# A change to a kernel

A Trainium2 kernel in Tile. Each change is traced through the code before it is run; then its result is given, and at the end why.

## The inputs

From the reference program:

~~~python
D_MODEL = 1024
BATCH = 1
SEQ = 1024
DEPTH = 1
HG_HEADS = 4
HG_DK = 128
HG_DV = 128
HG_CHUNK = 64
HG_QK_WIDTH = HG_HEADS * HG_DK
HG_V_WIDTH = HG_HEADS * HG_DV
ATT_Q_HEADS = 8
ATT_KV_HEADS = 2
ATT_GROUP = ATT_Q_HEADS // ATT_KV_HEADS
ATT_HEAD_DIM = 64
ATT_Q_WIDTH = ATT_Q_HEADS * ATT_HEAD_DIM
ATT_KV_WIDTH = ATT_KV_HEADS * ATT_HEAD_DIM
WINDOW = 128
ATT_BLOCK = 128
PROJ_SIZES = (HG_QK_WIDTH, HG_QK_WIDTH, HG_V_WIDTH, HG_V_WIDTH,
              ATT_Q_WIDTH, ATT_KV_WIDTH, ATT_KV_WIDTH, D_MODEL, D_MODEL)
PROJ_WIDTH = sum(PROJ_SIZES)
N_GROUPS = 4
EXPERTS_PER_GROUP = 8
N_EXPERTS = N_GROUPS * EXPERTS_PER_GROUP
TOP_K_IN_GROUP = 2
D_EXPERT = 512
MOE_BLOCK = 256
DN_ALPHA = (2.0 * DEPTH) ** 0.25
DN_BETA = (8.0 * DEPTH) ** -0.25
LN_EPS = 1e-5
RMS_EPS = 1e-6
NEG_INF = -1e30
kernel_name = "hybrid_hgrn2_swa_hiermoe_deepnorm"
_drawn_inputs = setup_inputs
def setup_inputs(seed: int = 0) -> dict:
    key = jax.random.key(seed)
    ks = jax.random.split(key, 20)
    n = jax.random.normal
    f32 = jnp.float32
    L = DEPTH
    return {
        "x": n(ks[0], (BATCH, SEQ, D_MODEL), f32),
        "lb_logits": 0.1 * n(ks[1], (DEPTH + 1, HG_QK_WIDTH), f32),
        "w_in": n(ks[2], (L, D_MODEL, PROJ_WIDTH), f32) * D_MODEL ** -0.5,
        "hg_norm_w": 1.0 + 0.02 * n(ks[3], (L, HG_DV), f32),
        "sinks": 0.5 * n(ks[4], (L, ATT_Q_HEADS), f32),
        "w_branch_a": n(ks[5], (L, HG_V_WIDTH, D_MODEL), f32) * HG_V_WIDTH ** -0.5,
        "w_branch_b": n(ks[6], (L, ATT_Q_WIDTH, D_MODEL), f32) * ATT_Q_WIDTH ** -0.5,
        "w_out": n(ks[7], (L, D_MODEL, D_MODEL), f32) * (D_MODEL ** -0.5 * DN_BETA),
        "ln1_g": 1.0 + 0.02 * n(ks[8], (L, D_MODEL), f32),
        "ln1_b": 0.02 * n(ks[9], (L, D_MODEL), f32),
        "router_group_w": n(ks[10], (L, D_MODEL, N_GROUPS), f32) * D_MODEL ** -0.5,
        "router_group_b": 0.01 * n(ks[11], (L, N_GROUPS), f32),
        "router_expert_w": n(ks[12], (L, D_MODEL, N_EXPERTS), f32) * D_MODEL ** -0.5,
        "router_expert_b": 0.01 * n(ks[13], (L, N_EXPERTS), f32),
        "w_exp_gate": n(ks[14], (L, N_EXPERTS, D_MODEL, D_EXPERT), f32) * D_MODEL ** -0.5,
        "w_exp_up": n(ks[15], (L, N_EXPERTS, D_MODEL, D_EXPERT), f32) * D_MODEL ** -0.5,
        "w_exp_down": n(ks[16], (L, N_EXPERTS, D_EXPERT, D_MODEL), f32) * (D_EXPERT ** -0.5 * DN_BETA),
        "ln2_g": 1.0 + 0.02 * n(ks[17], (L, D_MODEL), f32),
        "ln2_b": 0.02 * n(ks[18], (L, D_MODEL), f32),
    }
def setup_inputs(seed=0):
    import zlib
    import numpy as np
    out = dict(_drawn_inputs(seed))
    spreads = {}
    factors = {'lb_logits': 7.395,
     'hg_norm_w': 22.478,
     'sinks': 19.7,
     'router_group_b': 25.445,
     'router_expert_b': 5.706,
     'ln2_g': 8.265,
     'ln2_b': 8.349}
    for name, (base, spread) in spreads.items():
        noise = np.random.default_rng([zlib.crc32(name.encode()), seed]).standard_normal(out[name].shape)
        drawn = base * np.exp(spread * noise) if base else spread * noise
        out[name] = __import__('jax').numpy.asarray(drawn.astype(out[name].dtype))
    for name, factor in factors.items():
        out[name] = (out[name] * factor).astype(out[name].dtype)
    return out
~~~

## The kernel

This version passes the check below. Parts that the changes do not touch are left out, as marked.

~~~python
import numpy as np
import concourse.bass as bass
import concourse.tile as tile
from concourse import mybir
F32 = mybir.dt.float32
F32R = mybir.dt.float32r
I32 = mybir.dt.int32
AF = mybir.ActivationFunctionType
ALU = mybir.AluOpType
AX = mybir.AxisListType
PSUM = bass.MemoryType.PSUM
DRAM = bass.MemoryType.DRAM
T = 1024
D = 1024
NE = 32
ALPHA = 2.0 ** 0.25
LN_EPS = 1e-5
RMS_EPS = 1e-6
NEG = -1e30
FAR = 2048.0
LAST = (15, 23, 31)
ORDER = tuple(e for e in range(NE) if e not in LAST) + LAST
LEVELS = (64, 32, 16, 8, 4, 2, 1)
def constants():
    r = np.arange(128)[:, None]
    c = np.arange(128)[None, :]
    parts = {}
    parts["ident"] = (r == c)
    parts["le"] = (r <= c)
    parts["lt"] = (r < c)
    parts["gt"] = (r > c)
    parts["ones"] = np.ones((128, 128))
    parts["slot"] = np.tile(np.arange(128)[None, :], (128, 1))
    parts["low"] = np.tile(np.arange(32)[None, :] - 64, (128, 1))
    parts["group"] = np.tile(np.arange(32)[None, :] // 8 - 64, (128, 1))
    parts["tok"] = np.arange(8)[None, :] * 128 + r - FAR
    for h in LEVELS[2:]:
        parts[f"lev{h}"] = (r // (2 * h) == c // (2 * h)) & (r % (2 * h) < h) & (c % (2 * h) >= h)
    slope = 2.0 ** -(np.arange(8) + 1.0)
    dist = np.mod(r - c, 128)
    parts["alibi"] = np.concatenate([-slope[2 * i + par] * dist for par in range(2) for i in range(4)], axis=1)
    where, at, arrays = {}, 0, []
    for k, a in parts.items():
        a = np.asarray(a, np.float32)
        where[k] = (at, at + a.shape[1])
        at += a.shape[1]
        arrays.append(a)
    return np.ascontiguousarray(np.concatenate(arrays, axis=1)), where
CONST, WHERE = constants()
NCORE = WHERE["tok"][1]
class Builder:
    S2 = {"ob", "as", "aph", "apl", "ach", "acl", "oT", "hq", "hk", "hl", "hv", "hg", "hkd", "hkT", "hqb", "hst", "hE", "hS", "hsq", "ho",
          "rxT", "rlT", "hh", "hth", "htl"}
    NQ = 36
    NX = 9
    NRAW = 29
    LA = 3
    def __init__(self, tc, aps):
        self.tc, self.nc, self.a = tc, tc.nc, aps
    def tile(self, shape, dt, tag, bufs, name=None):
        name = name or tag
        if tag in self.S2:
            tag, bufs = "s2", self.n2
        pool = self.base if tag in ("q4", "st2", "base") else self.sb
        if tag == "base":
            tag = name
        return pool.tile(list(shape), dt, name=name, tag=tag, bufs=bufs)
    def q4(self, shape, dt=F32, name="q4"):
        return self.tile(shape, dt, "q4", self.NQ, name)
    def st2(self, shape=(128, 512)):
        return self.tile(shape, F32, "st2", 4)
    def bank(self, tag, shape=(128, 512)):
        return self.ps.tile(list(shape), F32, name=tag, tag=tag, bufs=self.banks[tag])
    def split(self, hi, lo, src, eng=None):
        self.nc.scalar.copy(hi, src)
        (eng or self.nc.vector).tensor_sub(lo, src, hi.bitcast(F32))
    def mm3(self, out, lh, ll, rh, rl, start, stop):
        mm = self.nc.tensor.matmul
        mm(out, lh, rh, start=start, stop=False)
        mm(out, lh, rl, start=False, stop=False)
        mm(out, ll, rh, start=False, stop=stop)
    def c(self, name):
        lo, hi = WHERE[name]
        return self.const[:, lo:hi]
    def warm(self, n):
        if n:
            ps = self.bank("mm")
            for _ in range(n):
                self.nc.tensor.matmul(ps[:, 0:128], self.c("ident"), self.c("ident"), start=True, stop=True)
    WARM = {63: 11, 65: 5, 66: 14, 67: 5}
    def pe_order(self):
        return self.tc.manual_schedule(engines={mybir.EngineType.PE})
    def all_order(self):
        e = mybir.EngineType
        return self.tc.manual_schedule(engines={e.PE, e.Activation, e.DVE, e.Pool, e.SP})
    def x4(self, shape=(128, D), dt=F32, name="x4"):
        return self.tile(shape, dt, "x4", self.NX, name)
    def setup(self):
        nc, a = self.nc, self.a
        nc.scalar.preload_act_table_set("natural_log_exp_and_others")
        self.const = self.tile([128, NCORE], F32, "base", 1, "const")
        self.mhalf = self.tile([128, 8], F32, "base", 1, "mhalf")
        nc.vector.memset(self.mhalf, -0.5)
        dr = self.dr
        self.x1d = dr.tile([T, D], F32, name="x1d")
        self.zd = dr.tile([T, D], F32, name="zd")
        self.oad = dr.tile([4, 128, T], F32, name="oad")
        self.obd = dr.tile([4, 128, T], F32, name="obd")
        self.gated = dr.tile([16, 128, T], F32, name="gated")
        self.hq = dr.tile([128, 4, T], F32, name="hqd")
        self.hk = dr.tile([128, 4, T], F32, name="hkd")
        self.hl = dr.tile([128, 4, T], F32, name="hld")
        self.hv = dr.tile([T, 512], F32, name="hvd")
        self.hg = dr.tile([T, 512], F32, name="hgd")
        self.tab = dr.tile([128, 64], F32, name="tab")
    def setup_more(self):
        nc, a = self.nc, self.a
        nc.sync.dma_start(self.const, a["const"][:, 0:NCORE])
        lo, hi = WHERE["alibi"]
        self.alibi = self.tile([128, hi - lo], F32, "alibi", 1)
        nc.sync.dma_start(self.alibi, a["const"][:, lo:hi])
        self.sink = self.tile([128, 8], F32, "sink", 1)
        nc.sync.dma_start(self.sink, a["sinks"].partition_broadcast(128))
        self.negc = self.tile([128, 1], F32, "negc", 1)
        nc.vector.memset(self.negc, NEG)
    def load_x(self, half, j):
        raw = self.q4([128, 2, 512], name="xr")
        self.nc.sync.dma_start(raw, self.a["xt"][half, j])
        return raw
    def split_x(self, half, raws):
        self.xh.append([])
        self.xl.append([])
        for raw in raws:
            h, l = self.q4([128, 2, 512], F32R, "xh"), self.q4([128, 2, 512], F32R, "xl")
            self.split(h, l, raw)
            self.xh[half].append(h)
            self.xl[half].append(l)
            yield
    def xT(self, k, t0, n):
        half, o = t0 // 512, t0 % 512
        return self.xh[half][k // 2][:, k % 2, o:o + n], self.xl[half][k // 2][:, k % 2, o:o + n]
    def wload(self, c0):
        return [self.wload_half(c0, q) for q in range(2)]
    def wload_half(self, c0, q):
        raw = self.q4([128, 4, 256], name=f"wr{c0}")
        self.nc.sync.dma_start(raw, self.a["w_in"][c0 // 256, q])
        return raw
    def wsplit(self, raws):
        return [self.wsplit_half(raw) for raw in raws]
    def wsplit_half(self, raw):
        h = self.q4([128, 4, 256], F32R, "wh")
        l = self.q4([128, 4, 256], F32R, "wl")
        self.split(h, l, raw)
        return h, l
    def proj_T(self, w, ct, half):
        ps = self.bank("mm")
        s = slice(ct * 128, ct * 128 + 128)
        for k in range(8):
            h, l = w[k // 4]
            xh, xl = self.xT(k, half * 512, 512)
            self.mm3(ps, h[:, k % 4, s], l[:, k % 4, s], xh, xl, k == 0, k == 7)
            yield 0.64
        return ps
    def proj_t(self, w, pair):
        ps = self.bank("mm", (128, 2, 256))
        for i in range(2):
            for k in range(8):
                h, l = w[k // 4]
                xh, xl = self.xT(k, (2 * pair + i) * 128, 128)
                self.mm3(ps[:, i], xh, xl, h[:, k % 4], l[:, k % 4], k == 0, k == 7)
                yield 0.32
        return ps
    @staticmethod
    def run(gen):
        while True:
            try:
                next(gen)
            except StopIteration as e:
                return e.value
    @staticmethod
    def weave(main, filler, total, start=0.0):
        fed, t = 0.0, 0.0
        for i, fn in enumerate(main):
            while t is not None and fed < start + i * (total - start) / len(main):
                t = next(filler, None)
                fed += t or 0.0
            fn()
        while t is not None:
            t = next(filler, None)
    def att_proj(self):
# ... lines 191 to 201 left out
        self.aq = [self.q4([128, 4, 256], name=f"aq{i}") for i in range(4)]
        def keep(ps, ch, ct, half):
            for b in range(2):
                nc.scalar.activation(self.aq[2 * half + b][:, 2 * ch + ct], ps[:, 256 * b:256 * b + 256], AF.Copy, scale=0.125)
        def query(w, ch, half):
            for ct in range(2):
                keep(self.run(self.proj_T(w, ct, half)), ch, ct, half)
        def first():
            w, xs = [], self.split_x(0, x0)
# ... lines 211 to 218 left out
            for ct, gen in enumerate(gens):
                keep(self.run(gen), 0, ct, 0)
            return w
        w = first()
# ... lines 223 to 230 left out
        self.av = self.tile([128, 8, 2, 2, 64], F32R, "av", 1)
        self.ksh = self.tile([128, 2, 2, 128], F32R, "ksh", 1)
        self.ksl = self.tile([128, 2, 2, 128], F32R, "ksl", 1)
        vts = []
        for half in range(2):
            s = slice(half * 512, half * 512 + 512)
            ps = self.run(self.proj_T(w, 0, half))
            nc.scalar.copy(self.ak[:, s], ps)
# ... lines 239 to 248 left out
    def attention(self):
        nc = self.nc
        lo, hi = slice(0, 64), slice(64, 128)
        V = {}
        def prep(n):
            o = (n % 2) * 128
            q = self.aq[n // 2]
            qs = self.tile([128, 2, 4, 128], F32R, "aqs", 2)
# ... lines 257 to 260 left out
            cs = n % 2
            kb = slice(n * 128, n * 128 + 128)
            for g, own, other in ((0, lo, hi), (1, hi, lo)):
                nc.scalar.copy(self.ksh[own, g, cs], self.ak[own, kb])
# ... lines 265 to 268 left out
        def scores(n, g):
# ... lines 270 to 272 left out
            for i in range(4):
                ks = slice(0, 2) if n else slice(cs, cs + 1)
                nc.tensor.matmul(sc[:, i, ks], qs[:, g, i], self.ksh[:, i // 2, ks], start=True, stop=False)
                nc.tensor.matmul(sc[:, i, ks], qs[:, g, i], self.ksl[:, i // 2, ks], start=False, stop=True)
            s = self.tile([128, 4, 128], F32, "as", 2)
            for b in range(2):
                nc.scalar.copy(s[:, 2 * b:2 * b + 2], sc[:, 2 * b:2 * b + 2, cs])
            mask = self.c("lt").bitcast(I32)[:, None, :]
            if n:
                for b in range(2):
                    nc.vector.copy_predicated(s[:, 2 * b:2 * b + 2], mask.to_broadcast([128, 2, 128]), sc[:, 2 * b:2 * b + 2, pv])
            else:
                nc.vector.copy_predicated(s, mask.to_broadcast([128, 4, 128]), self.negc[:, :, None].to_broadcast([128, 4, 128]))
            if g == 1 and n < 7:
                prep(n + 1)
            nc.vector.tensor_add(s, s, self.alibi[:, 512 * g:512 * g + 512].rearrange("p (h k) -> p h k", h=4))
            m = self.tile([128, 4], F32, "am", 2)
            nc.vector.tensor_reduce(m, s, axis=AX.X, op=ALU.max)
            nc.vector.tensor_tensor(m, m, self.sink[:, g::2], op=ALU.max)
            sk = self.tile([128, 4], F32, "ask", 2)
            nc.vector.tensor_sub(sk, self.sink[:, g::2], m)
            nm = self.tile([128, 4], F32, "anm", 2)
            nc.vector.tensor_scalar(nm, m, -1.0, None, op0=ALU.mult)
            nc.scalar.activation(sk, sk, AF.Exp)
            den = self.tile([128, 4], F32, "ad", 2)
# ... lines 298 to 300 left out
            nc.vector.reciprocal(den, den)
            nc.vector.tensor_mul(s, s, den[:, :, None].to_broadcast([128, 4, 128]))
            V["s", n, g] = s
        def turn(n, g):
# ... lines 305 to 308 left out
            parts = [self.tile([128, 4, 128], F32R, nm, 2) for nm in ("aph", "apl")]
            self.split(*parts, pt)
            V["p", n, g] = [(n, parts)]
            if n:
                le, gt = (self.c(nm)[:, None, :].to_broadcast([128, 4, 128]) for nm in ("le", "gt"))
                own = [self.tile([128, 4, 128], F32R, nm, 2) for nm in ("ach", "acl")]
                for p, to in zip(parts, own):
                    nc.vector.tensor_mul(to, p.bitcast(F32), le)
                    nc.gpsimd.tensor_mul(p, p.bitcast(F32), gt)
                V["p", n, g] = [(n, own), (n - 1, parts)]
        def values(n, g):
            o_ps = self.bank("pa", (128, 4, 128))
            todo = [(b, p) for b, parts in V.pop(("p", n, g)) for p in parts]
            for j in range(2):
                for k, (b, p) in enumerate(todo):
                    nc.tensor.matmul(o_ps[:, 2 * j:2 * j + 2], self.av[:, b, j], p[:, 2 * j:2 * j + 2],
                                     start=k == 0, stop=k == len(todo) - 1)
            if g == 0:
                V["o", n] = self.tile([128, 4, 128], F32, "oT", 3)
            o = V["o", n][hi if g else lo]
            low = self.tile([128, 4, 128], F32, "ob", 2)[lo]
            nc.scalar.copy(low, o_ps[hi])
            nc.vector.tensor_add(o, o_ps[lo], low)
            if g:
                self.store_T(V.pop(("o", n)), self.obd, n)
        prep(0)
        groups = []
        for n in range(8):
            for g in range(2):
                at = 8 * n + 4 * g
                groups += [(at, lambda n=n, g=g: scores(n, g)), (at + 5.5, lambda n=n, g=g: turn(n, g)),
                           (at + 10.6, lambda n=n, g=g: values(n, g))]
        return [fn for _, fn in sorted(groups, key=lambda t: t[0])]
    def out_T(self, src, dst, n, tag):
        nc = self.nc
        ps = self.bank(tag, (128, 4, 128))
        for k in range(4):
            nc.tensor.transpose(ps[:, k], src[:, k * 128:k * 128 + 128], self.c("ident"))
        t = self.tile([128, 4, 128], F32, "oT", 3)
        nc.scalar.copy(t, ps)
        self.store_T(t, dst, n)
    def store_T(self, t, dst, n):
        self.nc.sync.dma_start(dst.rearrange("k p t -> p k t")[:, :, n * 128:n * 128 + 128], t)
    def hg_consts(self):
        nc, a = self.nc, self.a
        l = self.tile([128, 2, 4], F32, "lbl", 1)
        nc.sync.dma_start(l, a["lb"].rearrange("n (h p) -> p n h", p=128))
        m = self.tile([128, 4], F32, "lbm", 1)
        self.tc.keep_in_program_order(nc.vector.tensor_tensor(m, l[:, 0], l[:, 1], op=ALU.max))
        nc.vector.tensor_sub(l, l, m[:, None, :].to_broadcast([128, 2, 4]))
        nc.scalar.activation(l, l, AF.Exp)
        nc.vector.tensor_add(m, l[:, 0], l[:, 1])
        nc.vector.reciprocal(m, m)
        self.lb = self.tile([128, 4], F32, "lb", 1)
        self.om = self.tile([128, 4], F32, "om", 1)
        nc.vector.tensor_mul(self.lb, l[:, 0], m)
        nc.vector.tensor_scalar(self.om, self.lb, -1.0, 1.0, op0=ALU.mult, op1=ALU.add)
        self.nw = self.tile([128, 128], F32, "base", 1, "nw")
        nc.sync.dma_start(self.nw, a["norm_w"].partition_broadcast(128))
    def stream(self):
        plan = [(self.forget, 512), (self.forget, 768), (self.query, 0), (self.query, 256), (self.value, 1024), (self.value, 1280),
                (self.gate, 1536), (self.gate, 1792), None] + [(self.branch_gate, 2816 + 256 * i) for i in range(8)]
        cols = [p[1] for p in plan if p]
        raws = [self.wload(cols.pop(0)), self.wload(cols.pop(0))]
        w = self.wsplit(raws.pop(0))
        for p in plan:
            if p is None:
                yield None
                continue
            gen = p[0](p[1], w)
            yield next(gen)
            w = self.wsplit(raws.pop(0)) if raws else None
            if cols:
                raws.append(self.wload(cols.pop(0)))
            yield from gen
    def token_rows(self, d, pair, c0):
        return d.rearrange("(n p) c -> p n c", p=128)[:, 2 * pair:2 * pair + 2, c0:c0 + 256]
    def forget(self, c0, w):
        nc = self.nc
        for half in range(2):
            for ct in range(2):
                hd = (c0 - 512) // 128 + ct
                ts = slice(half * 512, half * 512 + 512)
                ps = yield from self.proj_T(w, ct, half)
                e = self.st2()
                nc.scalar.activation(e, ps, AF.Exp, scale=-1.0)
                nc.scalar.activation(e, e, AF.Ln, bias=1.0)
                nc.scalar.activation(e, e, AF.Exp, scale=-1.0)
                nc.vector.tensor_scalar(e, e, self.om[:, hd:hd + 1], self.lb[:, hd:hd + 1], op0=ALU.mult, op1=ALU.add)
                lf = self.st2()
                nc.scalar.activation(lf, e, AF.Ln)
                nc.vector.tensor_scalar(e, e, -1.0, 1.0, op0=ALU.mult, op1=ALU.add)
                nc.sync.dma_start(self.hk[:, hd, ts], e)
                nc.sync.dma_start(self.hl[:, hd, ts], lf)
    def query(self, c0, w):
        for half in range(2):
            for ct in range(2):
                ps = yield from self.proj_T(w, ct, half)
                e = self.silu(ps, (128, 512))
                self.nc.sync.dma_start(self.hq[:, c0 // 128 + ct, half * 512:half * 512 + 512], e)
    def value(self, c0, w):
        for pair in range(4):
            ps = yield from self.proj_t(w, pair)
            e = self.st2((128, 2, 256))
            self.nc.scalar.copy(e, ps)
            self.nc.sync.dma_start(self.token_rows(self.hv, pair, c0 - 1024), e)
    def gate(self, c0, w):
        for pair in range(4):
            ps = yield from self.proj_t(w, pair)
            e = self.silu(ps, (128, 2, 256))
            ev = e.rearrange("p i (h v) -> p (i h) v", v=128)
            self.nc.vector.tensor_mul(ev, ev, self.nw[:, None, :].to_broadcast([128, 4, 128]))
            self.nc.sync.dma_start(self.token_rows(self.hg, pair, c0 - 1536), e)
    def branch_gate(self, c0, w):
        nc = self.nc
        for ct in range(2):
            for half in range(2):
                ps = yield from self.proj_T(w, ct, half)
                e = self.st2()
                nc.scalar.activation(e, ps, AF.Tanh, scale=0.5)
                nc.vector.tensor_scalar(e, e, 0.5, 0.5, op0=ALU.mult, op1=ALU.add)
                nc.sync.dma_start(self.gated[(c0 - 2816) // 128 + ct, :, half * 512:half * 512 + 512], e)
    def silu(self, ps, shape):
        nc = self.nc
        e = self.st2(shape)
        nc.scalar.activation(e, ps, AF.Tanh, scale=0.5)
        nc.vector.tensor_scalar(e, e, 0.5, 0.5, op0=ALU.mult, op1=ALU.add)
        nc.vector.tensor_mul(e, e, ps)
        return e
    def hgrn(self):
        nc = self.nc
        mm = nc.tensor.matmul
        V = {}
        lo, hi = WHERE[f"lev{LEVELS[2]}"][0], WHERE["lev1"][1]
        lev = self.tile([128, hi - lo], F32, "lev", 1)
        nc.sync.dma_start(lev, self.a["const"][:, lo:hi])
        def mask(name):
            m = self.c("ident") if name == 0 else lev[:, WHERE[f"lev{name}"][0] - lo:WHERE[f"lev{name}"][1] - lo]
            return m.bitcast(I32)[:, None, :].to_broadcast([128, 4, 128])
        def load(n):
            t0 = slice(n * 128, n * 128 + 128)
            for nm, src in (("hl", self.hl[:, :, t0]), ("hk", self.hk[:, :, t0]), ("hq", self.hq[:, :, t0]),
                            ("hv", self.hv[t0].rearrange("p (h k) -> p h k", h=4)),
                            ("hg", self.hg[t0].rearrange("p (h k) -> p h k", h=4))):
                V[nm, n] = self.tile([128, 4, 128], F32, nm, 2)
                nc.sync.dma_start(V[nm, n], src)
        def prep_diag(n):
            V["st", n] = self.tile([128, 4, 128], F32, "hst", 1)
            nc.gpsimd.memset(V["st", n], 0.0)
        def diag(n):
            pp = self.bank("pb", (128, 4, 128))
            for hd in range(4):
                mm(pp[:, hd], V["hk", n][:, hd], V["hq", n][:, hd], start=True, stop=True)
            nc.vector.copy_predicated(V["st", n], mask(0), pp)
        def prep_level(n, h):
            q, kT, b = V["hq", n], V["hk", n], V["hl", n]
            ns = 4 * (64 // h)
            def view(t):
                return t.rearrange("p h (s two x) -> p (h s) two x", two=2, x=h)
            e = self.tile([128, 4, 128], F32, "hE", 2)
            ev, bv, qv, kv = view(e), view(b), view(q), view(kT)
            ref = bv[:, :, 0, h - 1:h].to_broadcast([128, ns, h])
            nc.scalar.activation(ev[:, :, 1], bv[:, :, 1], AF.Exp)
            if h > 1:
                nc.vector.tensor_sub(ev[:, :, 0], ref, bv[:, :, 0])
                nc.scalar.activation(ev[:, :, 0], ev[:, :, 0], AF.Exp)
                nc.vector.tensor_mul(ev[:, :, 0], ev[:, :, 0], kv[:, :, 0])
            else:
                nc.gpsimd.tensor_copy(ev[:, :, 0], kv[:, :, 0])
            nc.vector.tensor_mul(ev[:, :, 1], ev[:, :, 1], qv[:, :, 1])
            nc.vector.tensor_add(bv[:, :, 1], bv[:, :, 1], ref)
            V["e", n, h] = e
        def level(n, h):
            e, st = V.pop(("e", n, h)), V["st", n]
            pp = self.bank("pb", (128, 4, 128))
            for hd in range(4):
                if h == 64:
                    mm(pp[0:64, hd, 64:128], e[:, hd, 0:64], e[:, hd, 64:128], start=True, stop=True)
                elif h == 32:
                    mm(pp[0:32, hd, 32:64], e[:, hd, 0:32], e[:, hd, 32:64], start=True, stop=True)
                    mm(pp[64:96, hd, 96:128], e[:, hd, 64:96], e[:, hd, 96:128], start=True, stop=True)
                else:
                    mm(pp[:, hd], e[:, hd], e[:, hd], start=True, stop=True)
            if h == 64:
                nc.scalar.copy(st[0:64, :, 64:128], pp[0:64, :, 64:128])
            elif h == 32:
                nc.scalar.copy(st[0:32, :, 32:64], pp[0:32, :, 32:64])
                nc.scalar.copy(st[64:96, :, 96:128], pp[64:96, :, 96:128])
            else:
                nc.vector.copy_predicated(st, mask(h), pp)
        def prep_decay(n):
            b = V["hl", n]
            kdT = self.tile([128, 4, 128], F32, "hkT", 1)
            for hd in range(4):
                nc.scalar.activation(kdT[:, hd], b[:, hd], AF.Exp, scale=-1.0, bias=b[:, hd, 127:128])
            nc.vector.tensor_mul(kdT, kdT, V["hk", n])
            qb = self.tile([128, 4, 128], F32, "hqb", 1)
            nc.scalar.activation(qb, b, AF.Exp)
            ebl = self.tile([128, 4], F32, "hebl", 2)
            nc.gpsimd.tensor_copy(ebl, qb[:, :, 127])
            nc.vector.tensor_mul(qb, qb, V["hq", n])
            V["d", n] = kdT, qb, ebl
        def decay(n):
            kdT, _, _ = V["d", n]
            kp = self.bank("pb", (128, 4, 128))
            for hd in range(4):
                nc.tensor.transpose(kp[:, hd], kdT[:, hd], self.c("ident"))
            kd = self.tile([128, 4, 128], F32, "hkd", 1)
            nc.scalar.copy(kd, kp)
            V["kd", n] = kd
        def state(n):
            kd, v, ebl = V.pop(("kd", n)), V["hv", n], V["d", n][2]
            sp = self.bank("pb", (128, 4, 128))
            for hd in range(4):
                mm(sp[:, hd], kd[:, hd], v[:, hd], start=True, stop=True)
            S = self.tile([128, 4, 128], F32, "hS", 2)
            if n == 0:
                nc.scalar.copy(S, sp)
            else:
                for hd in range(4):
                    nc.vector.scalar_tensor_tensor(S[:, hd], V["S", n - 1][:, hd], ebl[:, hd:hd + 1], sp[:, hd],
                                                   op0=ALU.mult, op1=ALU.add)
            V["S", n] = S
        def output(n):
            st, v, qb, gt = V.pop(("st", n)), V["hv", n], V["d", n][1], V["hg", n]
            op = self.bank("pb", (128, 4, 128))
            for hd in range(4):
                mm(op[:, hd], st[:, hd], v[:, hd], start=True, stop=n == 0)
                if n:
                    mm(op[:, hd], qb[:, hd], V["S", n - 1][:, hd], start=False, stop=True)
            sq = self.tile([128, 4, 128], F32, "hsq", 1)
            nc.scalar.activation(sq, op, AF.Square)
            ss = self.tile([128, 4], F32, "hss", 2)
            nc.vector.tensor_reduce(ss, sq, axis=AX.X, op=ALU.add)
            self.rsqrt(ss, 1.0 / 128, RMS_EPS)
            o = self.tile([128, 4, 128], F32, "ho", 2)
            for hd in range(4):
                nc.vector.scalar_tensor_tensor(o[:, hd], op[:, hd], ss[:, hd:hd + 1], gt[:, hd], op0=ALU.mult, op1=ALU.mult)
            V["o", n] = o
        def out(n):
            self.out_T(V.pop(("o", n)).rearrange("p h d -> p (h d)"), self.oad, n, "pb")
        none = lambda: None
        groups = []
        for n in range(8):
            at = 11 * n
            groups.append((at, lambda n=n: prep_diag(n), lambda n=n: diag(n)))
            for i, h in enumerate(reversed(LEVELS)):
                pre = lambda n=n, h=h: prep_level(n, h)
                if i == 3 and n < 7:
                    pre = lambda n=n, h=h: (load(n + 1), prep_level(n, h))
                groups.append((at + 1 + i, pre, lambda n=n, h=h: level(n, h)))
            groups.append((at + 8, lambda n=n: prep_decay(n), lambda n=n: decay(n)))
            groups.append((at + 10.5, none, lambda n=n: state(n)))
            groups.append((at + 9.6, none, lambda n=n: output(n)))
            groups.append((at + 13.5, none, lambda n=n: out(n)))
        groups.sort(key=lambda t: t[0])
        load(0)
        ahead = 2
        for _, pre, _ in groups[:ahead]:
            pre()
        def group(i):
            if i + ahead < len(groups):
                groups[i + ahead][1]()
            groups[i][2]()
        return [lambda i=i: group(i) for i in range(len(groups))]
    def rsqrt(self, ap, scale, eps):
        nc = self.nc
        nc.vector.tensor_scalar(ap, ap, scale, eps, op0=ALU.mult, op1=ALU.add)
        nc.gpsimd.tensor_tensor(ap, ap, self.mhalf[:, 0:ap.shape[1]], op=ALU.pow)
    def mixing_loads(self):
        nc = self.nc
        self.stages, self.late_stages = {}, {}
        self.wab, self.ot, self.gates = {}, {}, {}
        wv = [self.a[nm].rearrange("(k p) c -> p k c", p=128) for nm in ("w_a", "w_b")]
        def load_wab(jt, when):
            raw = self.q4([128, 2, 4, 128], name="wab")
            for i in range(2):
                nc.sync.dma_start(raw[:, i], wv[i][:, :, jt * 128:jt * 128 + 128])
            self.at(2 * when, lambda: self.halves(self.wab, jt, raw), True)
        def load_o(b, half, nm, j):
            raw = self.q4([128, 2, 512], name=f"o{nm}")
            d = self.obd if nm == "b" else self.oad
            nc.sync.dma_start(raw, d.rearrange("k p t -> p k t")[:, 2 * j:2 * j + 2, half * 512:half * 512 + 512])
            self.at(2 * b + 2, lambda: self.halves(self.ot, (nm, j), raw))
        def load_gates(half, jt):
            self.gates[jt] = []
            for b in range(2):
                g = self.st2()
                nc.sync.dma_start(g, self.gated[8 * b + jt, :, half * 512:half * 512 + 512])
                self.gates[jt].append(g)
        return load_wab, load_o, load_gates
    def at(self, b, fn, first=False):
        d = self.stages.setdefault(b, [])
        d.insert(0 if first else len(d), fn)
    def halves(self, dst, key, raw, eng=None):
        h, l = self.q4(raw.shape, F32R, "h"), self.q4(raw.shape, F32R, "l")
        self.split(h, l, raw, eng)
        dst[key] = h, l
    def mixing_start(self):
        load_wab, load_o, load_gates = self.loads = self.mixing_loads()
        def first():
            for j in range(4):
                load_o(-2, 0, "ba"[j // 2], j % 2)
        def second():
            for fn in self.stages.pop(-2):
                fn()
            for jt in range(2):
                load_wab(jt, -1)
            load_gates(0, 0)
        def third():
            for fn in self.stages.pop(-2):
                fn()
            load_wab(2, 1)
        return first, second, third
    def mixing(self):
        nc = self.nc
        g1, b1 = self.x4(name="ln1_g"), self.x4(name="ln1_b")
        self.wr = self.tile([128, 8, 36], F32, "wr", 1)
        self.br = self.tile([36, 1], F32, "br", 1)
        def constants():
            for t, name in ((g1, "ln1_g"), (b1, "ln1_b")):
                nc.sync.dma_start(t, self.a[name].partition_broadcast(128))
            nc.sync.dma_start(self.wr, self.a["w_r"].rearrange("(k p) c -> p k c", p=128))
            nc.sync.dma_start(self.br, self.a["b_r"][:, None])
        self.asum = None
        self.table = self.bank("tb", (128, 64))
        self.pa = self.bank("pa")
        self.rank = self.tile([128, 8, 2], F32, "rank", 1)
        self.eid = self.tile([128, 8, 2], F32, "eid", 1)
        self.wt = self.tile([128, 8, 2], F32, "wt", 1)
        wov = self.a["w_out"].rearrange("(k p) c -> p k c", p=128)
        wo, xr, mg, u, before = {}, {}, {}, {}, {}
        wab, ot, gates, stages, halves = self.wab, self.ot, self.gates, self.stages, self.halves
        load_wab, load_o, load_gates = self.loads
        def at(d, b, fn):
            d.setdefault(b, []).append(fn)
        def load_wo(b, p):
            raw = self.q4([128, 2, 512], name="wo")
            c, kp = p // 4, p % 4
            nc.sync.dma_start(raw, wov[:, 2 * kp:2 * kp + 2, c * 512:c * 512 + 512])
            self.at(2 * b + 2, lambda: halves(wo, p, raw, nc.gpsimd))
        def load_xr(i):
            xr[i] = self.x4(name="xr")
            nc.sync.dma_start(xr[i], self.a["x"][i * 128:i * 128 + 128, :])
        def branch(half, jt):
            pss = []
            h, l = wab.pop(jt)
            for b, nm in enumerate("ab"):
                ps = self.bank("mm")
                for k in range(4):
                    oh, ol = ot[nm, k // 2]
# ... lines 660 to 665 left out
            def post():
                ga, gb = gates.pop(jt)
                nc.vector.tensor_mul(ga, ga, pss[0])
                nc.vector.tensor_mul(gb, gb, pss[1])
                nc.vector.tensor_add(ga, ga, gb)
                mh, ml = mg[jt // 2]
                self.split(mh[:, jt % 2], ml[:, jt % 2], ga)
            return post
        def project(b, i, c):
            ps = self.bank("mm")
            s = slice((i % 4) * 128, (i % 4) * 128 + 128)
            for k in range(8):
                h, l = mg[k // 2]
# ... lines 679 to 682 left out
            if c == 0:
                u[i] = self.x4(name="u"), self.tile([128, 2, 6], F32, "lst", 2)
            def post():
                t, st = u[i]
                cs = slice(c * 512, c * 512 + 512)
                nc.vector.scalar_tensor_tensor(t[:, cs], xr[i][:, cs], ALPHA, ps, op0=ALU.mult, op1=ALU.add)
                nc.vector.bn_stats(st[:, c], t[:, cs])
                if c == 1:
                    mv = self.stats(st, LN_EPS)
                    self.at(2 * b + 2, lambda: norm(2 * b + 2, i, t, mv), True)
            return post
        def norm(b, i, t, mv):
# ... lines 695 to 706 left out
        def store(i, t):
            for d in (self.x1d, self.zd):
                nc.sync.dma_start(d[i * 128:i * 128 + 128, :], t)
# ... lines 710 to 733 left out
        while tick < 2 * len(main) or stages or self.late_stages:
# ... lines 735 to 753 left out
            if tick >= 2 * len(main) - 1:
                for _ in range(4 if tick < 2 * len(main) + 1 else 2):
                    self.fetch(True)
    def stats(self, st, eps):
        mv = self.tile([128, 2], F32, "lmv", 2)
        self.nc.vector.bn_aggr(mv, st)
        self.rsqrt(mv[:, 1:2], 1.0, eps)
        return mv
    def scale(self, t, mv, g, b, c):
        stt = self.nc.vector.scalar_tensor_tensor
        cs = slice(c * 512, c * 512 + 512)
        stt(t[:, cs], t[:, cs], mv[:, 0:1], g[:, cs], op0=ALU.subtract, op1=ALU.mult)
        stt(t[:, cs], t[:, cs], mv[:, 1:2], b[:, cs], op0=ALU.mult, op1=ALU.add)
    def bcast(self, name, tag):
        t = self.x4(name=name)
        self.nc.sync.dma_start(t, self.a[name].partition_broadcast(128))
        return t
    def small(self, n, nm, bufs=1):
        return self.tile([128] + (list(n) if isinstance(n, tuple) else [n]), F32, "r" + nm, bufs)
    BATCHES = ((0, 1), (4, 5, 6, 10, 14)), ((2, 3), (4, 5, 6, 10, 14)), ((4, 5), (2, 3, 4, 6, 7)), ((6, 7), (1, 2, 2, 3, 4))
    def router(self, batch):
        nc, vec, t = self.nc, self.nc.vector, self.small
        V = {}
        low = self.c("low")
        n = len(batch)
        lT = self.tile([36, n, 128], F32, "rlT", 1)
        def turn(i, x1):
            V["xT", i] = []
            for j in range(2):
                ps = self.bank("pb", (128, 4, 128))
                for k in range(4):
                    nc.tensor.transpose(ps[:, k], x1[:, (4 * j + k) * 128:(4 * j + k + 1) * 128], self.c("ident"))
                xT = self.tile([128, 4, 128], F32, "rxT", 2)
                nc.scalar.copy(xT, ps)
                V["xT", i].append(xT)
        def logits(i, _):
            lg = self.pa[0:36, 0:128]
            for j, xT in enumerate(V.pop(("xT", i))):
                for k in range(4):
                    nc.tensor.matmul(lg, self.wr[:, 4 * j + k], xT[:, k], start=j + k == 0, stop=j == 1 and k == 3)
            nc.scalar.activation(lT[:, i - batch[0]], lg, AF.Identity, bias=self.br)
        def first_max(vals, w, nm, ix):
            mx = t((n, 1), nm + "m")
            vec.tensor_reduce(mx, vals, axis=AX.X, op=ALU.max)
            c = t((n, w), nm + "c")
            for k in range(n):
                vec.scalar_tensor_tensor(c[:, k], vals[:, k], mx[:, k], low[:, 0:w], op0=ALU.is_ge, op1=ALU.mult)
            vec.tensor_reduce(ix, c, axis=AX.X, op=ALU.min)
            return mx
        def choose():
# ... lines 804 to 810 left out
            for k in range(n):
                vec.tensor_scalar(em[:, k], self.c("group"), gi[:, k], -3.0e38, op0=ALU.not_equal, op1=ALU.mult)
            vec.tensor_sub(ge, gl, gm.to_broadcast([128, n, 4]))
            nc.scalar.activation(ge, ge, AF.Exp)
            vec.tensor_add(em, em, el)
# ... lines 816 to 839 left out
        def place():
# ... lines 841 to 843 left out
            for k in range(n):
                nc.tensor.matmul(rk[:, k], self.c("lt"), asg[:, k], start=True, stop=sums[k] is None)
                if sums[k] is not None:
                    nc.tensor.matmul(rk[:, k], self.c("ones"), sums[k], start=False, stop=True)
            wt = self.wt[:, b0:b0 + n]
            pay = self.x4([128, n, 2, 2, 32], F32, "rpay")
# ... lines 850 to 868 left out
        def enter():
            at, pay = V["t"]
            for k in range(n):
                for j in range(2):
                    nc.tensor.matmul(self.table, at[:, k, j], pay[:, k, j].rearrange("p c e -> p (c e)"),
                                     start=batch[k] + j == 0, stop=batch[k] == 7 and j == 1)
        return turn, logits, choose, place, enter
    def slots(self):
# ... lines 877 to 880 left out
        self.gi = self.tile([128, 32], I32, "base", 1, "gi")
        self.tw = self.tile([128, 32], F32, "base", 1, "tw")
# ... lines 883 to 886 left out
        self.V = {}
        for i in range(self.LA):
            self.halve(i)
        cn = self.pa[:, 416:448]
        nc.tensor.matmul(cn, self.c("ones"), self.asum, start=True, stop=True)
        mx = self.tile([128, 1], F32, "cmx", 1)
        nc.vector.tensor_reduce(mx, cn, axis=AX.X, op=ALU.max)
        self.most = self.tile([128, 1], I32, "base", 1, "cmi")
        nc.vector.tensor_copy(self.most, mx)
        self.warm(20)
    def column(self, t, e):
        x = ORDER[e]
        return t[:, x:x + 1]
    def gather(self, e):
        if e < NE:
            self.gather_rows(self.xg[e % 2], self.x1d, e)
    def gather_rows(self, to, rows, e):
        self.nc.gpsimd.indirect_dma_start(to, None, rows, bass.IndirectOffsetOnAxis(ap=self.column(self.gi, e), axis=0),
                                          bounds_check=T - 1, oob_is_err=False)
    def accumulate(self, idx, y):
        self.nc.gpsimd.indirect_dma_start(self.zd, bass.IndirectOffsetOnAxis(ap=idx, axis=0), y, None,
                                          bounds_check=T - 1, oob_is_err=False, compute_op=ALU.add)
    def first_pieces(self):
        self.pieces = []
        def gu(e):
            self.pieces.extend((e, m, kp) for m in ("w_g", "w_u") for kp in range(4))
        def d(e):
            self.pieces.extend((e, "w_d", k) for k in range(4))
# ... lines 915 to 921 left out
    def whole(self, e, m):
        return self.pieces.index((e, m, 0)) >= self.first_whole
# ... lines 924 to 939 left out
    DEEP = 8
    def after(self, ins, other, why="order"):
        D_ = mybir.DependencyInfo(mybir.DependencyClass.Sync, mybir.DependencyReason.DATA)
        self.tc.add_manual_dep(getattr(ins, "ins", ins), getattr(other, "ins", other).name, D_, reason=why)
# ... lines 944 to 954 left out
        def post():
            whole = self.whole(e, "w_g")
            xh = self.x4([128, 8, 128], F32 if whole else F32R, "xh")
            xl = None if whole else self.x4([128, 8, 128], F32R, "xl")
            for j, ps in enumerate(pss):
                if whole:
                    nc.scalar.copy(xh[:, 4 * j:4 * j + 4], ps)
                else:
                    self.split(xh[:, 4 * j:4 * j + 4], xl[:, 4 * j:4 * j + 4], ps)
            self.V["x", e] = xh, xl
            self.gather(e + 2)
        return post
    def turn_h(self, e):
# ... lines 968 to 972 left out
        def post():
            if self.whole(e, "w_d"):
                th, tl = self.tile([128, 4, 128], F32, "hth", 2), None
                nc.scalar.copy(th, ps)
            else:
                th = self.tile([128, 4, 128], F32R, "hth", 2)
                tl = self.tile([128, 4, 128], F32R, "htl", 2)
                self.split(th, tl, ps)
            self.V["hT", e] = th, tl
        return post
    def product(self, out, xh, xl, h, l, start, stop):
        if l is None:
            self.nc.tensor.matmul(out, xh, h, start=start, stop=stop)
        else:
            self.mm3(out, xh, xl, h, l, start, stop)
    def piece(self, e, m, k):
        nc = self.nc
        part = lambda t, *i: None if t is None else t[(slice(None),) + i]
        if m == "w_d":
            th, tl = self.V["hT", e]
            if k == 0:
                self.V["d", e] = self.bank("mm"), self.bank("mm")
            if e == NE - 1:
                if k < 3:
# ... lines 997 to 1000 left out
            for c, j in todo:
                h, l = self.V["w", e, m, j]
                cs = slice(512 * c, 512 * c + 512)
                self.product(self.V["d", e][c], th[:, j], part(tl, j), h[:, 0, cs], part(l, 0, cs), j == 0, j == 3)
            return (lambda: self.result(e)) if k == 3 else None
        h, l = self.V.pop(("w", e, m, k))
        if k == 0:
            self.V[m, e] = self.bank("mm")
        ps = self.V[m, e]
        xh, xl = self.V["x", e]
# ... lines 1011 to 1014 left out
        def post():
            if m == "w_g":
                hh = self.tile([128, 512], F32, "hh", 2)
                nc.scalar.activation(hh, ps, AF.Silu)
                self.V["h", e] = hh
            else:
                hh = self.V["h", e]
                nc.vector.tensor_mul(hh, hh, ps)
        return post
    def result(self, e):
        nc = self.nc
        pss = self.V.pop(("d", e))
        tw = self.column(self.tw, e)
        if e >= NE - len(LAST):
            self.finish(e, pss, tw)
            return
        y = self.x4(name="y")
        for j, ps in enumerate(pss):
            nc.scalar.activation(y[:, j * 512:j * 512 + 512], ps, AF.Copy, scale=tw)
        self.accumulate(self.column(self.gi, e), y)
    def halve(self, i):
        if i >= len(self.pieces):
            return
        e, m, k = self.pieces[i]
        raw = self.raws.pop(i)
        if i >= self.first_whole:
            self.V["w", e, m, k] = raw, None
            return
        h = self.q4(raw.shape, F32R, name="eh")
        l = self.q4(raw.shape, F32R, name="el")
        self.split(h, l, raw)
        self.V["w", e, m, k] = h, l
    def step(self, at, fn):
        self.steps.setdefault(int(at), []).append(fn)
# ... lines 1049 to 1054 left out
        def turn(i, fn):
            post = fn()
            self.step(i + 1, post)
# ... lines 1058 to 1080 left out
    def final(self, first):
        nc = self.nc
        self.zs, self.zf, self.stores = [], {}, []
        def constants():
            self.g2 = self.bcast("ln2_g", "x4")
            self.b2 = self.bcast("ln2_b", "x4")
        def load(i):
            z = self.q4([128, D], name="z")
            nc.sync.dma_start(z, self.zd[i * 128:i * 128 + 128, :])
            self.zs.append(z)
        def rows(e):
            self.zf[e] = self.q4([128, D], name="zf")
            self.gather_rows(self.zf[e], self.zd, e)
        def sums(i):
            s = self.tile([128, 1], F32, "fs", 3)
            nc.scalar.activation(self.q4([128, D], name="w"), self.zs[i], AF.Copy, accum_out=s)
            return s
        def store(i):
            self.stores.append(nc.sync.dma_start(self.a["out"][i * 128:i * 128 + 128, :], self.zs[i]))
# ... lines 1100 to 1106 left out
    def norm2(self, z, s, then):
        nc, vec = self.nc, self.nc.vector
        m, v = self.tile([128, 1], F32, "fm", 3), self.tile([128, 1], F32, "fv", 3)
# ... lines 1110 to 1113 left out
        def square():
            nc.scalar.activation(self.q4([128, D], name="w"), z, AF.Square, bias=m, accum_out=v)
        def gain():
            self.rsqrt(v, 1.0 / D, LN_EPS / ALPHA ** 2)
            vec.scalar_tensor_tensor(z, z, m, self.g2, op0=ALU.add, op1=ALU.mult)
        def shift():
            vec.scalar_tensor_tensor(z, z, v, self.b2, op0=ALU.mult, op1=ALU.add)
            then()
# ... lines 1122 to 1124 left out
    def finish(self, e, pss, tw):
        nc = self.nc
        z, s = self.zf[e], self.tile([128, 2], F32, "fs2", 3)
        for j, ps in enumerate(pss):
            c = slice(j * 512, j * 512 + 512)
            nc.vector.scalar_tensor_tensor(z[:, c], ps, tw, z[:, c], op0=ALU.mult, op1=ALU.add, accum_out=s[:, j:j + 1])
        def write():
            ins = nc.gpsimd.indirect_dma_start(self.a["out"], bass.IndirectOffsetOnAxis(ap=self.column(self.gi, e), axis=0), z, None,
                                               bounds_check=T - 1, oob_is_err=False)
            for other in self.stores:
                self.after(ins, other)
        self.norm2(z, s, lambda: self.step(max(self.stored, self.now), write) if self.now < self.stored else write())
    def overflow(self):
        tc, nc = self.tc, self.nc
        rv = nc.values_load(self.most[0:1, 0:1], min_val=0, max_val=T, skip_runtime_bounds_check_because="counts of T tokens")
        with tc.If(rv > 128):
            with tc.For_i(128, rv, 128):
                self.next_places()
                with tc.For_i(0, NE, 1) as e:
                    self.more(e)
# ... lines 1145 to 1162 left out
    def more(self, e):
        nc = self.nc
        tb = self.tile([128, 2, 1], F32, "otb", 1)
        nc.sync.dma_start(tb, self.tab.rearrange("p (c e) -> p c e", c=2)[:, :, bass.ds(e, 1)])
        ix = self.tile([128, 1], I32, "oix", 1)
# ... lines 1168 to 1179 left out
        for nm in ("w_g", "w_u"):
            ps = self.bank("mm")
            for k in range(8):
                w = self.st2()
# ... lines 1184 to 1186 left out
        hh = self.tile([128, 512], F32, "hh", 2)
# ... lines 1188 to 1192 left out
        hT = self.tile([128, 4, 128], F32, "rxT", 2)
# ... lines 1194 to 1196 left out
        for j in range(2):
            ps = self.bank("mm")
            for k in range(4):
                w = self.st2()
# ... lines 1201 to 1204 left out
    def build(self):
        pool = self.tc.tile_pool
        with pool(name="base", bufs=1) as self.base, pool(name="dr", bufs=1, space=DRAM) as self.dr:
            self.setup()
            self.n2 = 13
            self.banks = {"mm": 3, "sc": 1, "pa": 3}
            with pool(name="sb1", bufs=1, reuse_waits="tile") as self.sb, \
                    pool(name="ps1", bufs=1, space=PSUM, reuse_waits="tile") as self.ps, self.pe_order():
# ... lines 1213 to 1216 left out
            self.n2 = 24
            self.banks = {"mm": 3, "pb": 5}
            with pool(name="sb2", bufs=1, reuse_waits="tile") as self.sb, \
                    pool(name="ps2", bufs=1, space=PSUM, reuse_waits="tile") as self.ps, self.pe_order():
# ... lines 1221 to 1225 left out
            with pool(name="sb3", bufs=1, reuse_waits="tile") as self.sb:
                self.banks = {"mm": 4, "pa": 1, "tb": 1, "pb": 2}
                with pool(name="ps3", bufs=1, space=PSUM, reuse_waits="tile") as self.ps:
                    with self.all_order():
                        self.mixing()
                        self.slots()
                    self.overflow()
                self.banks = {"mm": 4, "pb": 4}
                with pool(name="ps4", bufs=1, space=PSUM, reuse_waits="tile") as self.ps, self.all_order():
                    self.moe()
def gate_up(w):
    return np.ascontiguousarray(w.reshape(NE, 4, 2, 128, 512).transpose(0, 1, 3, 2, 4))
# ... lines 1238 to 1260 left out
def kernel(**inputs):
    import concourse.bacc as bacc
    from concourse.bass_utils import run_bass_kernel_spmd as run
    nc = bacc.Bacc("TRN2", target_bir_lowering=False, num_devices=1)
    arr = arrays(inputs)
    aps = {k: nc.dram_tensor(k, v.shape, F32, kind="ExternalInput").ap() for k, v in arr.items()}
    out = nc.dram_tensor("out", (1, T, D), F32, kind="ExternalOutput").ap()
    aps["out"] = out.rearrange("b t d -> (b t) d")
    with tile.TileContext(nc) as tc:
        Builder(tc, aps).build()
    return run(nc, [arr], core_ids=[0]).results[0]["out"]
~~~

## The check

Each version is built for the chip and then run in the instruction-level simulator with its race detector on. The run must end, and the outputs must be finite and agree with the reference within bounds. A version can fail by a data race, a semaphore race, a deadlock, NaN or inf, wrong values, a read of memory that it has not written, or a refusal by the build. The simulator fills memory that was never written with NaN and refuses most reads of bytes that still belong to an earlier tile. Tile gives a tile its slot at its first write; tiles of one tag take their slots in the order in which the code first writes them, while other ready work may be reordered; a deadlock over slots is found when the kernel is built. The race detector takes semaphore waits and drains, with what follows from them, as order. Queue order serves between TensorE's matmuls and transposes, except in the row-tile case below; on another engine it does not order a compute instruction's write after an earlier compute instruction's read, whatever the distance. It also counts as data races, when nothing orders them, two engines on one PSUM bank and 32-partition quadrant, reads included; two matmuls from different row tiles of one tiling mode into one bank and quadrant; and two Pool instructions in which different Q7 cores both read or both write the same 16 partitions, the cores being counted from each operand's start partition. A wait on an engine's compute instruction covers its earlier compute instructions. Most reads of SBUF or PSUM bytes last written under another tensor's name are refused, padding included.

## Change 1, to the kernel above

~~~diff
--- before.py
+++ after.py
@@ -20,6 +20,7 @@
 FAR = 2048.0
 LAST = (15, 23, 31)
 ORDER = tuple(e for e in range(NE) if e not in LAST) + LAST
+RUNS = [slice(b, b + 32) for b in range(0, 128, 32)]
 LEVELS = (64, 32, 16, 8, 4, 2, 1)
 def constants():
     r = np.arange(128)[:, None]
@@ -444,7 +445,11 @@
         nc.sync.dma_start(lev, self.a["const"][:, lo:hi])
         def mask(name):
             m = self.c("ident") if name == 0 else lev[:, WHERE[f"lev{name}"][0] - lo:WHERE[f"lev{name}"][1] - lo]
-            return m.bitcast(I32)[:, None, :].to_broadcast([128, 4, 128])
+            return m.bitcast(I32)
+        def keep(st, name, pp):
+            for b in RUNS:
+                m = mask(name)[b, b][:, None, :].to_broadcast([32, 4, 32])
+                nc.vector.copy_predicated(st[b, :, b], m, pp[b, :, b])
         def load(n):
             t0 = slice(n * 128, n * 128 + 128)
             for nm, src in (("hl", self.hl[:, :, t0]), ("hk", self.hk[:, :, t0]), ("hq", self.hq[:, :, t0]),
@@ -452,14 +457,17 @@
                             ("hg", self.hg[t0].rearrange("p (h k) -> p h k", h=4))):
                 V[nm, n] = self.tile([128, 4, 128], F32, nm, 2)
                 nc.sync.dma_start(V[nm, n], src)
+        def blocks(out, l, r):
+            for b in RUNS:
+                mm(out[b, b], l[:, b], r[:, b], start=True, stop=True)
         def prep_diag(n):
             V["st", n] = self.tile([128, 4, 128], F32, "hst", 1)
             nc.gpsimd.memset(V["st", n], 0.0)
         def diag(n):
             pp = self.bank("pb", (128, 4, 128))
             for hd in range(4):
-                mm(pp[:, hd], V["hk", n][:, hd], V["hq", n][:, hd], start=True, stop=True)
-            nc.vector.copy_predicated(V["st", n], mask(0), pp)
+                blocks(pp[:, hd], V["hk", n][:, hd], V["hq", n][:, hd])
+            keep(V["st", n], 0, pp)
         def prep_level(n, h):
             q, kT, b = V["hq", n], V["hk", n], V["hl", n]
             ns = 4 * (64 // h)
@@ -488,14 +496,14 @@
                     mm(pp[0:32, hd, 32:64], e[:, hd, 0:32], e[:, hd, 32:64], start=True, stop=True)
                     mm(pp[64:96, hd, 96:128], e[:, hd, 64:96], e[:, hd, 96:128], start=True, stop=True)
                 else:
-                    mm(pp[:, hd], e[:, hd], e[:, hd], start=True, stop=True)
+                    blocks(pp[:, hd], e[:, hd], e[:, hd])
             if h == 64:
                 nc.scalar.copy(st[0:64, :, 64:128], pp[0:64, :, 64:128])
             elif h == 32:
                 nc.scalar.copy(st[0:32, :, 32:64], pp[0:32, :, 32:64])
                 nc.scalar.copy(st[64:96, :, 96:128], pp[64:96, :, 96:128])
             else:
-                nc.vector.copy_predicated(st, mask(h), pp)
+                keep(st, h, pp)
         def prep_decay(n):
             b = V["hl", n]
             kdT = self.tile([128, 4, 128], F32, "hkT", 1)
~~~

### Trace

1. The diff, hunk by hunk.
- Hunk 1: adds `RUNS`, the slices 0:32, 32:64, 64:96, 96:128.
- Hunk 2: `mask` returns the plain [128, 128] I32 view. New `keep` issues four `copy_predicated` on `st[b, :, b]`, `mask[b, b]` and `pp[b, :, b]`, shape [32, 4, 32].
- Hunk 3: new `blocks` issues four matmuls into `out[b, b]`. `diag` uses `blocks` and `keep` on a "pb" bank.
- Hunk 4: `level` for h = 16, 8, 4, 2, 1 uses `blocks` and `keep`. The branches h = 64 and h = 32 stay. No tag, pool or `bufs` changes.

2. Do the masks hold a one outside the four diagonal 32×32 blocks? `lev{h}` needs `r // (2 * h) == c // (2 * h)`.
- h = 16: `r // 32 == c // 32`, exactly the blocks of `RUNS`. Row 5 selects columns 16..31, row 70 selects 80..95, row 111 selects 112..127.
- h = 8: `r // 16 == c // 16` implies the same block of 32. The same follows for 2h = 8, 4, 2, each dividing 32.
- `ident`: r == c lies on the diagonal.
- `LEVELS[2:]` is (16, 8, 4, 2, 1), the set that reaches the `else` branch.
Every selected element lies in a block that `keep` visits.

3. Is the slice of the mask right? `mask(name)[b, b]` takes partitions b and columns b of the view. For name 16, `lev[:, 0:128]`; for name 1, `lev[:, 512:640]`, with `hi - lo` = 5 × 128 = 640. For b = 96:128 and name 1 the columns are 608..639, the last of the tile. F32 and I32 are both 4 bytes, so the bitcast keeps the indices. `lev` is filled whole by `nc.sync.dma_start(lev, self.a["const"][:, lo:hi])` and `self.const` by the DMA in `setup_more`. `[:, None, :]` gives [32, 1, 32], broadcast to [32, 4, 32], equal to `st[b, :, b]`. The name `b` is local to `keep` and `blocks` and does not touch the `b` of `prep_level`.

4. Are the products the same numbers? A matmul gives `lhsT.T @ rhs`. With `l[:, b]` and `r[:, b]` both [128, 32], K = 128, M = 32, N = 32, and `out[i, j]` is the sum over p of `l[p, b0 + i] * r[p, b0 + j]`. That is element (b0 + i, b0 + j) of the old full product. In `diag`, l is `hk` and r is `hq`, the old order. The values copied into `st` are unchanged.

5. Is each matmul legal? `pp[:, hd]` is [128, 128] and `out[b, b]` starts at partition 0, 32, 64, 96. The Trainium skill, "TensorE: Matmul & The Clock Gate", states that the tile position follows the operands' start partitions at 0, 32, 64 or 96, and that a column tile writes PSUM partitions 32j to 32j+32. Both SBUF operands start at partition 0, so the positions are (0, 0), (0, 32), (0, 64), (0, 96). The second and the fourth are new, since the h = 32 branch uses only 0 and 64. The same page carries a remark on a hardware bug in "quadrant 3" of the `xbus_sel` table, a field it places on trn1's matmul, and it reports a measured 4×4 packing that uses all four column tiles. Position 96 is in the stated list. Byte offsets inside the bank: hd = 0, b0 = 0 gives 0..127; hd = 3, b0 = 96 gives (384 + 96) × 4 = 1920..2047, the end of the 2 KiB bank. The operands are F32 tiles as before.

6. Do sixteen `start=True` matmuls in one bank spoil each other? The Trainium skill, "PSUM — Partial Sum Buffer", states that a first matmul clears the written-bits, not the data, of the bank on the quadrants it writes. Quadrant 1 receives hd = 0 at columns 32..63, hd = 1 at 160..191, hd = 2 at 288..319, hd = 3 at 416..447. Each has `start=True, stop=True`, overwrites its own columns and accumulates nothing. The earlier heads' data survives. Later users of the bank open with `start=True` on all 128 partitions: in `output`, `mm(op[:, hd], st[:, hd], v[:, hd], start=True, ...)` precedes the accumulating matmul of the same head, so the bits left behind do no harm.

7. Is unwritten PSUM read? The tile `pp` is now written on a quarter of its elements. `keep` reads `pp[b, :, b]`: partitions b, all four heads, columns b. `blocks` wrote exactly these, for hd = 0..3, under the same tile. The off-diagonal blocks hold an earlier tile's bytes and no printed line reads them. The h = 64 and h = 32 branches take their own `self.bank("pb", ...)`.

8. Do the TensorE writes race? All sixteen span 128 rows from partition 0, so they share one row position and differ by column tile only. The check's rule concerns different row tiles. Queue order serves here, and the PSUM page allows different column tiles on one bank in disjoint partitions.

9. TensorE against VectorE on the bank: `keep` for b = 0:32 needs the four matmuls into quadrant 0, the last being hd = 3's first. Three later matmuls write quadrants 1, 2, 3 only. Even if that copy overlaps them, the quadrants differ. All sixteen matmuls come before `keep` in program order, so no write to quadrant q follows its read within the tile. Tile places the semaphores for these reads and for the reuse of the five "pb" slots after the four readers.

10. The VectorE operands. `st[b, :, b]` and the mask are in SBUF and both start at partition b0, and `pp[b, :, b]` starts there too, the only PSUM input. The Trainium skill, "VectorE: DVE Perf Modes", ties the hang and the refusal NCC_IBIR297 to SBUF inputs that start in different places; these start together. Dim 0 steps one partition over 32, from 0, 32, 64, 96.

11. Ordering on `st`. `nc.gpsimd.memset(V["st", n], 0.0)` writes the whole tile first, so each `keep` touches written bytes. Order for a block n: diag, then h = 1, 2, 4, 8, 16 on VectorE, then 32 and 64 on ScalarE. The four copies of one `keep` touch disjoint partitions. Successive levels touch the same blocks and Tile tracks them. The ScalarE copies write [0:32, 32:64], [64:96, 96:128] and [0:64, 64:128], disjoint from the diagonal blocks, so a lost overlap with the VectorE writes orders nothing that matters. `output` reads `st[:, hd]` whole and depends on every writer.

12. Slots and schedule. No `tile()` call is added or moved, and first writes keep their order under `pe_order`. `hgrn` has no dynamic loop in the printed lines. The matmul count of these steps goes from 8 × 6 × 4 = 192 to 768, the copies from 48 to 192. The call of `hgrn` in `build` is left out and is not judged.

13. Weighing. No fault certain or possible follows from the printed lines. The riskiest new access is the matmul into `out[96:128, 96:128]`, where a refusal by the build is the remaining risk; the stated positions 0/32/64/96 admit it. The next is the read of the partly written bank, closed by `pp[b, :, b]` matching `out[b, b]`. The version is expected to pass.

Verdict before the run: it passes the check (chance of passing: 82 in 100).

### Result

The version passed the check. It also gave the right result on a Trainium2 chip.

## Why change 1 passed

A near version read memory that it had not written, or went out of bounds:

~~~text
RuntimeError: Attempt to read data for psum tensor pb_3140 (id: 97) accessed memory that's potentially conflicting with
  - pa_2997 (line 73, 
~~~

From that version to this one:

~~~diff
--- before.py
+++ after.py
@@ -21,4 +21,5 @@
 LAST = (15, 23, 31)
 ORDER = tuple(e for e in range(NE) if e not in LAST) + LAST
+RUNS = [slice(b, b + 32) for b in range(0, 128, 32)]
 LEVELS = (64, 32, 16, 8, 4, 2, 1)
 def constants():
@@ -445,5 +446,9 @@
         def mask(name):
             m = self.c("ident") if name == 0 else lev[:, WHERE[f"lev{name}"][0] - lo:WHERE[f"lev{name}"][1] - lo]
-            return m.bitcast(I32)[:, None, :].to_broadcast([128, 4, 128])
+            return m.bitcast(I32)
+        def keep(st, name, pp):
+            for b in RUNS:
+                m = mask(name)[b, b][:, None, :].to_broadcast([32, 4, 32])
+                nc.vector.copy_predicated(st[b, :, b], m, pp[b, :, b])
         def load(n):
             t0 = slice(n * 128, n * 128 + 128)
@@ -454,6 +459,6 @@
                 nc.sync.dma_start(V[nm, n], src)
         def blocks(out, l, r):
-            for b in range(0, 128, 32):
-                mm(out[b:b + 32, b:b + 32], l[:, b:b + 32], r[:, b:b + 32], start=True, stop=True)
+            for b in RUNS:
+                mm(out[b, b], l[:, b], r[:, b], start=True, stop=True)
         def prep_diag(n):
             V["st", n] = self.tile([128, 4, 128], F32, "hst", 1)
@@ -463,5 +468,5 @@
             for hd in range(4):
                 blocks(pp[:, hd], V["hk", n][:, hd], V["hq", n][:, hd])
-            nc.vector.copy_predicated(V["st", n], mask(0), pp)
+            keep(V["st", n], 0, pp)
         def prep_level(n, h):
             q, kT, b = V["hq", n], V["hk", n], V["hl", n]
@@ -499,5 +504,5 @@
                 nc.scalar.copy(st[64:96, :, 96:128], pp[64:96, :, 96:128])
             else:
-                nc.vector.copy_predicated(st, mask(h), pp)
+                keep(st, h, pp)
         def prep_decay(n):
             b = V["hl", n]
~~~

The change shrinks what TensorE writes in the "pb" bank. `blocks` writes `out[b, b]` for four slices, 4 × 32 × 32 = 4096 of the 16384 elements of each head's [128, 128] view. The place most likely to break was the read that follows, and `keep` holds it: `nc.vector.copy_predicated(st[b, :, b], m, pp[b, :, b])` reads exactly those blocks. No value is lost, because `ident` and `lev16` to `lev1` select nothing outside them: `r // (2 * h) == c // (2 * h)` with 2h dividing 32.

The near version had `blocks` but still ran `nc.vector.copy_predicated(V["st", n], mask(0), pp)` over the whole tile. The rule is the check's and the message's, not the Trainium skill's: most reads of SBUF or PSUM bytes last written under another tensor's name are refused. The message names the tile `pb_3140` and the conflicting `pa_2997`; `pa` is a tag of the earlier pool `ps1`. It does not name the instruction. The likely one is the copy in the first `diag`, whose off-diagonal blocks still held attention data. The original kernel had the same whole read, and there `mm(pp[:, hd], ...)` wrote all 128 partitions and columns first.

The mask is zero on those blocks, so harm on a chip is unlikely; not run.

The trace in hindsight. Step 7 decided it: `pp[b, :, b]` in `keep` matches `out[b, b]` in `blocks`, the read that the near version lacked. Step 2 closed the values. One sentence of step 6 is false: later users of the bank do not all open with `start=True` on all 128 partitions, since the h = 64 and h = 32 branches and `blocks` itself write fewer. Its conclusion holds, because none of those matmuls accumulates and `output` opens each head as the step says. The doubt of steps 5 and 13, a refusal of the matmul into partitions 96:128, is settled: the build accepted it and the chip gave the right result. Step 13 ranked that matmul above the partial read, whereas the near version failed on the read. Step 12 left the call of `hgrn` unjudged because its lines are left out.

To carry over. When a change makes matmuls write only part of a PSUM tile, list every later read of that tile and compare its partitions and columns with those written. A `copy_predicated` over the whole tile counts in the simulator as a read of all of it, whatever the mask selects.
